# A change to a kernel

A Trainium2 kernel in Tile. Each change is traced through the code before it is run; then its result is given, and at the end why.

## The inputs

From the reference program:

~~~python
D_MODEL = 2048
BATCH = 1
SEQ = 256
DEPTH = 1
DEC_BATCH = 8
DEC_SEQ = 1
PAST_LEN = 2048
PAGE_SIZE = 128
GLA_HEADS = 4
GLA_DK = D_MODEL // 2
GLA_DV = D_MODEL
GLA_HK = GLA_DK // GLA_HEADS
GLA_HV = GLA_DV // GLA_HEADS
GLA_RANK = 16
GLA_GATE_NORM = 16.0
GLA_CHUNK = 64
CONV_DIM = D_MODEL // 2
CONV_K = 3
N_MEM = 256
MEM_HEADS = 4
MEM_DIM = D_MODEL // 2
MEM_HD = MEM_DIM // MEM_HEADS
D_FF = ((8 * D_MODEL // 3) + 127) // 128 * 128
FFN_CONV_K = 3
DN_ALPHA = (2 * DEPTH) ** 0.25
DN_BETA = (8 * DEPTH) ** -0.25
LN_EPS = 1e-5
RMS_EPS = 1e-6
SPLITS = (GLA_DK, GLA_DK, GLA_DV, GLA_DV, GLA_RANK, CONV_DIM, CONV_DIM, CONV_DIM, MEM_DIM, D_MODEL, D_MODEL, D_MODEL)
IN_COLS = sum(SPLITS)
SPLIT_POINTS = tuple(int(s) for s in np.cumsum(SPLITS)[:-1])
kernel_name = 'hybrid_gla_shortconv_memxattn_deepnorm_step'
~~~

The reference program's inputs, by name, type and shape:

~~~text
x_prompt: float32 [1, 256, 2048]
x_sample: float32 [8, 1, 2048]
mem_prompt: float32 [1, 256, 2048]
cache_mem_k: float32 [1, 8, 256, 4, 256]
cache_mem_v: float32 [1, 8, 256, 4, 256]
state_gla: float32 [1, 8, 4, 256, 512]
state_conv: float32 [1, 8, 2, 1024]
state_ffn_conv: float32 [1, 8, 2, 5504]
w_in: float32 [1, 2048, 16400]
w_gla_a2: float32 [1, 16, 1024]
b_gla_a2: float32 [1, 1024]
g_gla_norm: float32 [1, 512]
w_gla_out: float32 [1, 2048, 2048]
w_conv: float32 [1, 3, 1024]
w_conv_out: float32 [1, 1024, 2048]
w_mem_k: float32 [1, 2048, 1024]
w_mem_v: float32 [1, 2048, 1024]
w_mem_out: float32 [1, 1024, 2048]
w_o: float32 [1, 2048, 2048]
ln1_g: float32 [1, 2048]
ln1_b: float32 [1, 2048]
w_ffn_gate: float32 [1, 2048, 5504]
w_ffn_up: float32 [1, 2048, 5504]
w_ffn_conv: float32 [1, 3, 5504]
b_ffn_conv: float32 [1, 5504]
w_ffn_down: float32 [1, 5504, 2048]
ln2_g: float32 [1, 2048]
ln2_b: float32 [1, 2048]
~~~

## The kernel

This version passes the check below. Parts that the changes do not touch are left out, as marked.

~~~python
import math
from contextlib import ExitStack
import concourse.bass as bass
import concourse.tile as tile
from concourse import mybir
from concourse.masks import make_identity
from concourse._compat import with_exitstack
F32 = mybir.dt.float32
F32R = mybir.dt.float32r
I32 = mybir.dt.int32
AF = mybir.ActivationFunctionType
ALU = mybir.AluOpType
AX = mybir.AxisListType
PSUM = bass.MemoryType.PSUM
P = 128
NP = 256
NS = 8
NT = NP + NS
D = 2048
DFF = 5504
H = 4
HK = 256
HV = 512
ALPHA = 2.0 ** 0.25
LN_EPS = 1e-5
RMS_EPS = 1e-6
Q0, K0, V0, G0, A0, CB0, CC0, CH0, MQ0, ZA0, ZB0, ZM0 = (
    0, 1024, 2048, 4096, 6144, 6160, 7184, 8208, 9232, 10256, 12304, 14352)
@with_exitstack
def layer_kernel(ctx, tc, x_prompt, x_sample, mem_prompt, cache_mem_k, cache_mem_v, state_gla, state_conv,
# ... lines 31 to 34 left out
    V, S, G, T = nc.vector, nc.scalar, nc.gpsimd, nc.tensor
    sb = ctx.enter_context(tc.tile_pool(name="sb", bufs=1))
    ps = ctx.enter_context(tc.tile_pool(name="ps", bufs=1, space=PSUM))
    dr = ctx.enter_context(tc.tile_pool(name="dr", bufs=1, space=bass.MemoryType.DRAM))
    uid = [0]
    def nm(base):
        uid[0] += 1
        return f"{base}_{uid[0]}"
    def big(dt=F32, shape=(P, 4, NT)):
        return sb.tile(list(shape), dt, tag="T4", bufs=17, name=nm("T4"))
    def g4(dt=F32, shape=(P, 4, NT)):
        return sb.tile(list(shape), dt, tag="G4", bufs=4, name=nm("G4"))
    def t2(dt=F32, shape=(P, 2, NT)):
        return sb.tile(list(shape), dt, tag="T2", bufs=8, name=nm("T2"))
    def s4(shape, dt=F32):
        return sb.tile(list(shape), dt, tag="S4", bufs=3, name=nm("S4"))
    def tiny(shape, dt=F32):
        return sb.tile(list(shape), dt, tag="tiny", bufs=8, name=nm("ty"))
    def small():
        return ps.tile([P, 512], F32, tag="sm", bufs=2, name=nm("sm"))
    xc, xs = [], []
    for c in range(4):
        t = big(F32, (P, 2, 512))
        for m in range(2):
            (nc.sync if m else S).dma_start(t[:, m], x_prompt[0, m * P:(m + 1) * P, c * 512:(c + 1) * 512])
        xc.append(t)
        if c % 2 == 0:
            xs.append(s4((NS, 1024)))
            S.dma_start(xs[-1], x_sample[:, 0, c * 512:c * 512 + 1024])
    ident = sb.tile([P, P], F32, name="ident")
    make_identity(nc, ident)
    ones = sb.tile([P, P], F32, name="ones")
    V.memset(ones, 1.0 / D)
    onesm = sb.tile([P, P], F32, name="onesm")
    V.memset(onesm, 1.0 / 512.0)
    epsc = sb.tile([P, 2], F32, name="epsc")
# ... lines 71 to 73 left out
    for _ in range(9):
        T.matmul(warm[:, 0:P], ones, ones, start=True, stop=True)
    LEVELS = (1, 2, 4, 8, 16, 32, 64)
    NV = 8 + 16 + 16 + 24 + 4 + 32
    smask = sb.tile([P, NP], F32, name="smask")
    masks = sb.tile([P, len(LEVELS), P], F32, name="masks")
    strip = sb.tile([P, 2 * P], F32R, name="strip")
    hot64 = sb.tile([64, 32], F32R, name="hot64")
    hots = sb.tile([64, 2, 32], F32, name="hots")
    vcol = sb.tile([P, NV], F32, name="vcol")
    fcol = sb.tile([P, 172], F32, name="fcol")
    hot = lambda h, b: hot64[:, h * NS + b:h * NS + b + 1].to_broadcast([64, P])
    pick = lambda b: strip[:, P - b:2 * P - b]
    def constants():
# ... lines 88 to 109 left out
        pt = small()
        T.transpose(pt[:, 0:NV], vrow, ident[:NV, :NV])
        V.tensor_copy(vcol, pt[:, 0:NV])
        pt = small()
# ... lines 114 to 119 left out
        for li, l in enumerate(LEVELS):
# ... lines 121 to 137 left out
    def put(load, work):
        queue.append([load, work, None])
    def ahead(n):
        k = 0
        for it in queue:
            if it[0] is not None:
                it[2] = it[0]()
                it[0] = None
            if it[2] is not None:
                k += 1
            if k >= n:
                break
    def pop():
        ahead(1)
        it = queue.pop(0)
        it[1](it[2])
        ahead(2)
    gens = []
    def step():
        if gens and next(gens[0], None) is None:
            gens.pop(0)
    waiting = []
    def later(n, f):
        waiting.append((clock[0] + n, f))
    def due(all_=False):
        for it in [w for w in waiting if all_ or w[0] <= clock[0]]:
            waiting.remove(it)
            it[1]()
    def tick():
        clock[0] += 1
        due()
        step()
        if queue and clock[0] % clock[1] == 0:
            pop()
    def flush():
        while queue:
            pop()
        while waiting:
            due(True)
    def finish():
        while gens:
            step()
        while waiting:
            due(True)
    lead = [0]
    def granule(srcs, n, ncols):
        lead[0] += 1
        with tc.high_priority(offset=0 if lead[0] <= 8 else 700):
            st = sb.tile([P, n, ncols], F32, tag="ws", bufs=4, name=nm("ws"))
            for a, o in srcs:
                c = a.shape[-1]
                nc.sync.dma_start(st[:, :, o:o + c], a.rearrange("(k p) c -> p k c", p=P))
        with tc.high_priority(offset=450):
            wh = sb.tile([P, n, ncols], F32R, tag="wh", bufs=3, name=nm("wh"))
            wl = sb.tile([P, n, ncols], F32R, tag="wl", bufs=3, name=nm("wl"))
            S.copy(wh, st)
            V.tensor_sub(wl, st, wh.bitcast(F32))
        return wh, wl
    def group(srcs, nk, xh, xl, k0=0, gk=2):
        ncols = sum(c for _, _, c in srcs)
        nt = (ncols + P - 1) // P
        pts = [ps.tile([P, 512], F32, tag="mm", bufs=5, name=nm("mm")) for _ in range(nt)]
        for g in range(0, nk, gk):
            n = min(gk, nk - g)
            o, lst = 0, []
            for w, c0, c in srcs:
                lst.append((w[(k0 + g) * P:(k0 + g + n) * P, c0:c0 + c], o))
                o += c
            wh, wl = granule(lst, n, ncols)
            for j in range(nt):
                cs = slice(j * P, (j + 1) * P)
                for t in range(n):
                    kt = g + t
                    T.matmul(pts[j][:, :NT], wh[:, t, cs], xh(kt), start=(kt == 0), stop=False)
                    T.matmul(pts[j][:, :NT], wh[:, t, cs], xl(kt), start=False, stop=False)
                    T.matmul(pts[j][:, :NT], wl[:, t, cs], xh(kt), start=False, stop=(kt == nk - 1))
            tick()
        return [p[:, :NT] for p in pts]
    def split(dh, dl, src):
        S.copy(dh, src)
        V.tensor_sub(dl, src, dh.bitcast(F32))
    XH = sb.tile([P, 16, NT], F32R, tag="XH", name="XH")
    XL = sb.tile([P, 16, NT], F32R, tag="XL", name="XL")
    for kt in range(16):
        pt = small()
        for m in range(2):
            T.transpose(pt[:, m * P:(m + 1) * P], xc[kt // 4][:, m, kt % 4 * P:(kt % 4 + 1) * P], ident)
        T.transpose(pt[:, NP:NT], xs[kt // 8][:, kt % 8 * P:(kt % 8 + 1) * P], ident[:NS, :NS])
        split(XH[:, kt], XL[:, kt], pt[:, :NT])
    xh = lambda kt: XH[:, kt]
    xl = lambda kt: XL[:, kt]
    win = w_in[0]
    view = lambda tiles: (lambda kt: tiles[kt // 4][:, kt % 4])
    mqT = []
    qs = sb.tile([P, 2, H, 16], F32R, name="qs")
    for c in range(2):
        pm = group([(win, MQ0 + c * 512, 512)], 16, xh, xl)
        t = big()
        for j in range(4):
            (S.copy if j % 2 else V.tensor_copy)(t[:, j], pm[j])
        tv = t.rearrange("p (h d) t -> p d h t", d=2)[:, :, :, NP:NT]
        for d in range(2):
            a = qs[:, d, 2 * c:2 * c + 2]
            V.tensor_copy(a[:, :, 0:8], tv[:, d])
            V.tensor_sub(a[:, :, 8:16], tv[:, d], a[:, :, 0:8].bitcast(F32))
        mqT.append(t)
        if c == 0:
            constants()
# ... lines 246 to 250 left out
    qr = sb.tile([64, HK], F32R, name="qr")
    pt = small()
# ... lines 253 to 258 left out
        pt = small()
        kt = 2 * k2_
# ... lines 261 to 266 left out
    ls = sb.tile([P, 2, 32], F32, name="ls")
    pS = sb.tile([P, 2, 32], F32, name="pS")
    omS = sb.tile([P, 8, NS], F32, name="omS")
    def key_unit(b, c):
        def load():
            kc = s4((P, 2, 512))
            nc.sync.dma_start(kc, cache_mem_k[0, b, :, 2 * c:2 * c + 2].rearrange("(t m) h d -> m t (h d)", m=P))
            return kc
        def work(kc):
            pb = small()
            for hh in range(2):
                T.matmul(pb[:, hh * HK:(hh + 1) * HK], hot(2 * c + hh, b), qr, start=True, stop=True)
            for hh in range(2):
                i = b * H + 2 * c + hh
                for m in range(2):
                    junk = t2(F32, (P, HK))
                    V.scalar_tensor_tensor(junk, kc[:, m, hh * HK:(hh + 1) * HK], 1.0, pb[:, hh * HK:(hh + 1) * HK],
                                           ALU.mult, ALU.mult, accum_out=ls[:, m, i:i + 1])
        put(load, work)
    def softmax_unit(_):
        pt = small()
# ... lines 288 to 296 left out
        pt = small()
# ... lines 298 to 300 left out
    def sum_rows(accs, b, z, dst):
# ... lines 302 to 304 left out
        def product():
            if b == 0:
                accs[0] = ps.tile([P, 512], F32, tag="acc", bufs=1, name=nm("acc"))
            T.matmul(accs[0], pick(b), zh, start=(b == 0), stop=False)
            T.matmul(accs[0], pick(b), zl, start=False, stop=(b == NS - 1))
            if b == NS - 1:
                r = t2(F32, (NS, 512))
                S.copy(r, accs[0][0:NS])
                later(1, lambda: turn(r))
        def turn(r):
            pt = small()
            for j in range(4):
                T.transpose(pt[:, j * NS:(j + 1) * NS], r[:, j * P:(j + 1) * P], ident[:NS, :NS])
            V.tensor_copy(dst, pt[:, 0:4 * NS].rearrange("p (j b) -> p j b", j=4))
        later(1, product)
    vacc = [None]
    def value_unit(b, c):
        def load():
            vc = s4((P, 2, 512))
            nc.sync.dma_start(vc, cache_mem_v[0, b, :, 2 * c:2 * c + 2].rearrange("(t m) h d -> m t (h d)", m=P))
            return vc
        def work(vc):
            z = t2(F32, (P, 512))
            for hh in range(2):
                i = b * H + 2 * c + hh
                ds = slice(hh * HK, (hh + 1) * HK)
                S.activation(z[:, ds], vc[:, 0, ds], AF.Copy, scale=pS[:, 0, i:i + 1])
                V.scalar_tensor_tensor(z[:, ds], vc[:, 1, ds], pS[:, 1, i:i + 1], z[:, ds], ALU.mult, ALU.add)
            sum_rows(vacc, b, z, omS[:, 4 * c:4 * c + 4])
        put(load, work)
# ... lines 335 to 339 left out
    for name, w, dst in (("k", w_mem_k[0], o_mk), ("v", w_mem_v[0], o_mv)):
        mt_ = [big(F32, (P, 1024)) for _ in range(2)]
        for c in range(2):
            pts = [ps.tile([P, 512], F32, tag="mm", bufs=5, name=nm("mm")) for _ in range(2)]
            for g in range(0, 16, 2):
                wh, wl = granule([(w[g * P:(g + 2) * P, c * 512:(c + 1) * 512], 0)], 2, 512)
                for m in range(2):
                    ms = slice(m * P, (m + 1) * P)
                    for t in range(2):
                        kt = g + t
                        a, b = mh[kt // 4][:, kt % 4, ms], ml[kt // 4][:, kt % 4, ms]
                        T.matmul(pts[m], a, wh[:, t], start=(kt == 0), stop=False)
                        T.matmul(pts[m], a, wl[:, t], start=False, stop=False)
                        T.matmul(pts[m], b, wh[:, t], start=False, stop=(kt == 15))
                tick()
            for m in range(2):
                (S.copy if m else V.tensor_copy)(mt_[m][:, c * 512:(c + 1) * 512], pts[m])
        for m in range(2):
            G.dma_start(dst[0, 0, m * P:(m + 1) * P].rearrange("m h d -> m (h d)"), mt_[m])
        mtok[name] = mt_
        if name == "k":
            mkT = []
# ... lines 362 to 411 left out
    aT = sb.tile([16, NT], F32, name="aT")
# ... lines 413 to 415 left out
    qks = sb.tile([P, 2, H, 2, NS], F32, name="qks")
    eas = sb.tile([P, H, 2, NS], F32, name="eas")
    vs = sb.tile([P, 4, H, 16], F32R, name="vs")
    spill = dr.tile([H, P, 1536], F32, name="spill")
    o_heads = []
    def head(h, q, k, vf):
        la = t2()
        mn = t2()
        for kt in range(2):
# ... lines 425 to 428 left out
        S.activation(la, la, AF.Exp, scale=-1.0)
        S.activation(la, la, AF.Ln, bias=1.0)
# ... lines 431 to 433 left out
        L = t2(F32, (P, 2, NP))
        for kt in range(2):
# ... lines 436 to 444 left out
        intra = sc[:, 0:3:2, :]
        def gram(a, b, blocks):
            pg = small()
            for i, (s0, t0) in enumerate(blocks):
                for kt in range(2):
                    T.matmul(pg[:, i * P:(i + 1) * P], a[:, kt, s0:s0 + P], b[:, kt, t0:t0 + P],
                             start=(kt == 0), stop=(kt == 1))
            return pg
        yield 1
        DIAG = ((0, 0), (P, P))
        pg = gram(k, q, DIAG)
        V.tensor_tensor(intra, pg[:, 0:256].rearrange("p (i t) -> p i t", t=P),
                        ident.unsqueeze(1).to_broadcast([P, 2, P]), ALU.mult)
        pending = []
        def level(li, E):
            pg = gram(E, E, DIAG)
            V.copy_predicated(intra, masks[:, li].unsqueeze(1).to_broadcast([P, 2, P]).bitcast(I32),
                              pg[:, 0:256].rearrange("p (i t) -> p i t", t=P))
        for li, l in enumerate(LEVELS):
            E = t2(F32, (P, 2, NP))
# ... lines 465 to 478 left out
            V.tensor_mul(Eb[:, :, :, 0:l], Eb[:, :, :, 0:l], kb[:, :, :, 0:l])
            V.tensor_mul(Eb[:, :, :, l:2 * l], Eb[:, :, :, l:2 * l], qb[:, :, :, l:2 * l])
            pending.append((li, E))
            if li:
                level(*pending.pop(0))
            yield 1
        E = t2(F32, (P, 2, NP))
        RD = t2(F32, (P, 2, NP))
# ... lines 487 to 497 left out
        G.tensor_copy(Rc[:, :, 3], Dc[:, :, 3])
        S.activation(E, E, AF.Exp, scale=1.0 / 16.0)
        V.tensor_mul(E[:, :, 0:P], E[:, :, 0:P], k[:, :, 0:P])
        V.tensor_mul(E[:, :, P:NP], E[:, :, P:NP], q[:, :, P:NP])
        level(*pending.pop(0))
        yield 1
        pg = gram(E, E, ((0, P),))
        V.tensor_copy(sc[:, 1], pg[:, 0:P])
        S.activation(RD, RD, AF.Exp, scale=1.0 / 16.0)
        V.tensor_mul(RD, RD, k[:, :, 0:NP])
        yield 1
        vt = big(F32, (P, 2, 512))
        for st in range(2):
            pt = small()
# ... lines 512 to 515 left out
        kd = t2(F32, (P, 2, NP))
        pt = small()
# ... lines 518 to 525 left out
        for j in range(4):
            pt = small()
            T.matmul(pt[:, 0:NP], vt[:, 0, j * P:(j + 1) * P], sc[:, 0:2].rearrange("p a b -> p (a b)"),
                     start=True, stop=False)
            T.matmul(pt[:, P:NP], vt[:, 1, j * P:(j + 1) * P], sc[:, 2], start=False, stop=True)
            (S.copy if j % 2 else V.tensor_copy)(oh[:, j, 0:NP], pt[:, 0:NP])
    def final_state(h):
        vt = s4((P, 2, 512))
        kd = t2(F32, (P, 2, NP))
        nc.sync.dma_start(vt.rearrange("p s v -> p (s v)"), spill[h, :, 0:1024])
        nc.sync.dma_start(kd.rearrange("p s v -> p (s v)"), spill[h, :, 1024:1536])
        sfin = g4(F32, (P, 2, 512))
        for kt in range(2):
            pt = small()
            for st in range(2):
                T.matmul(pt, kd[:, st, kt * P:(kt + 1) * P], vt[:, st], start=(st == 0), stop=(st == 1))
            S.copy(sfin[:, kt], pt)
        G.dma_start(o_pgla[0, 0, h].rearrange("(k p) v -> p k v", p=P), sfin)
    def step_unit(h, b):
        def load():
            sg = s4((P, 2, 512))
            nc.sync.dma_start(sg, state_gla[0, b, h].rearrange("(k p) v -> p k v", p=P))
            return sg
        def work(sg):
            pb = small()
            T.matmul(pb, hot(h, b), vr, start=True, stop=True)
            for kt in range(2):
                S.activation(sg[:, kt], sg[:, kt], AF.Copy, scale=eas[:, h, kt, b:b + 1])
                V.scalar_tensor_tensor(sg[:, kt], pb, qks[:, 1, h, kt, b:b + 1], sg[:, kt], ALU.mult, ALU.add)
            G.dma_start(o_sgla[0, b, h].rearrange("(k p) v -> p k v", p=P), sg)
            z = t2(F32, (P, 512))
            S.activation(z, sg[:, 0], AF.Copy, scale=qks[:, 0, h, 0, b:b + 1])
            V.scalar_tensor_tensor(z, sg[:, 1], qks[:, 0, h, 1, b:b + 1], z, ALU.mult, ALU.add)
            sum_rows(vacc, b, z, o_heads[h][:, :, NP:NT])
        put(load, work)
    for pair in range(2):
        pq = group([(win, Q0 + pair * 512, 512)], 16, xh, xl)
        q2 = big()
        for j in range(4):
            S.activation(q2[:, j], pq[j], AF.Copy, scale=1.0 / 16.0)
        pk = group([(win, K0 + pair * 512, 512)], 16, xh, xl)
        k2 = big()
        for j in range(4):
            S.copy(k2[:, j], pk[j])
        for i, t in enumerate((q2, k2)):
            V.tensor_copy(qks[:, i, 2 * pair:2 * pair + 2].rearrange("p h k b -> p (h k) b"), t[:, :, NP:NT])
        for hh in range(2):
            h = pair * 2 + hh
            pv = group([(win, V0 + h * 512, 512)], 16, xh, xl)
            vf = big()
            for j in range(4):
                (S.copy if j % 2 else V.tensor_copy)(vf[:, j], pv[j])
            V.tensor_copy(vs[:, :, h, 0:8], vf[:, :, NP:NT])
            V.tensor_sub(vs[:, :, h, 8:16], vf[:, :, NP:NT], vs[:, :, h, 0:8].bitcast(F32))
            o_heads.append(big())
            gens.append(head(h, q2[:, 2 * hh:2 * hh + 2], k2[:, 2 * hh:2 * hh + 2], vf))
    flush()
    for c in range(2):
        split(omh[c][:, :, NP:NT], oml[c][:, :, NP:NT], omS[:, 4 * c:4 * c + 4])
    vr = sb.tile([64, 512], F32R, name="vr")
    pt = small()
# ... lines 587 to 594 left out
    for c in range(4):
        pz = group([(win, ZM0 + c * 512, 512)], 16, xh, xl)
        sg = g4()
        for j in range(4):
            S.activation(sg[:, j], pz[j], AF.Sigmoid)
        pm = group([(w_mem_out[0], c * 512, 512)], 8, view(omh), view(oml))
        m = big()
        for j in range(4):
            V.tensor_mul(m[:, j], sg[:, j], pm[j])
        merged.append(m)
    def dwconv(acc, z, st, w0, w1, w2, bias=None):
        if bias is None:
            S.activation(acc, z, AF.Copy, scale=w2)
        else:
            S.activation(acc, z, AF.Identity, scale=w2, bias=bias)
        V.scalar_tensor_tensor(acc[:, 1:NP], z[:, 0:NP - 1], w1, acc[:, 1:NP], ALU.mult, ALU.add)
        V.scalar_tensor_tensor(acc[:, 2:NP], z[:, 0:NP - 2], w0, acc[:, 2:NP], ALU.mult, ALU.add)
        V.scalar_tensor_tensor(acc[:, NP:NT], st[:, 1:16:2], w1, acc[:, NP:NT], ALU.mult, ALU.add)
        V.scalar_tensor_tensor(acc[:, NP:NT], st[:, 0:16:2], w0, acc[:, NP:NT], ALU.mult, ALU.add)
    def last_rows(z, n, c0, o_p, o_s):
        pt = small()
        for j in range(n):
            T.transpose(pt[0:10, j * P:(j + 1) * P], z[:, j], ident)
        r = t2(F32, (10, n * P))
        V.tensor_copy(r, pt[0:10, 0:n * P])
        G.dma_start(o_p[0, 0, :, c0:c0 + n * P], r[0:2])
        G.dma_start(o_s[0, :, 1, c0:c0 + n * P], r[2:10])
    def past(src, c0, n):
        r = t2(F32, (16, n * P))
        G.dma_start(r, src[0, :, :, c0:c0 + n * P].rearrange("b j c -> (b j) c"))
        def turn():
            pt = small()
            for j in range(n):
                T.transpose(pt[:, j * 16:(j + 1) * 16], r[:, j * P:(j + 1) * P], ident[:16, :16])
            t = sb.tile([P, n, 16], F32, tag="past", bufs=2, name=nm("past"))
            V.tensor_copy(t, pt[:, 0:16 * n].rearrange("p (j c) -> p j c", j=n))
            return t
        return turn
    G.dma_start(o_sconv[0, :, 0], state_conv[0, :, 1])
    G.dma_start(o_sffn[0, :, 0], state_ffn_conv[0, :, 1])
    uh, ul = [], []
    for c in range(2):
        st = past(state_conv, c * 512, 4)
        pc = group([(win, CC0 + c * 512, 512)], 16, xh, xl)
        st = st()
        z = g4()
        for j in range(4):
            (S.copy if j % 2 else V.tensor_copy)(z[:, j], pc[j])
        pc = group([(win, CH0 + c * 512, 512)], 16, xh, xl)
        u = g4()
        for j in range(4):
            V.tensor_mul(z[:, j], z[:, j], pc[j])
        for j in range(4):
            i = c * 4 + j
            dwconv(u[:, j], z[:, j], st[:, j], wc_c(0, i), wc_c(1, i), wc_c(2, i))
        last_rows(z[:, :, NP - 2:NT], 4, c * 512, o_pconv, o_sconv)
        pc = group([(win, CB0 + c * 512, 512)], 16, xh, xl)
        a, b = big(F32R), big(F32R)
        for j in range(4):
            V.tensor_mul(u[:, j], u[:, j], pc[j])
        for j in range(4):
            split(a[:, j], b[:, j], u[:, j])
        uh.append(a)
        ul.append(b)
    for c in range(4):
        pz = group([(win, ZB0 + c * 512, 512)], 16, xh, xl)
        sg = g4()
        for j in range(4):
            S.activation(sg[:, j], pz[j], AF.Sigmoid)
        pm = group([(w_conv_out[0], c * 512, 512)], 8, view(uh), view(ul))
        for j in range(4):
            V.tensor_mul(sg[:, j], sg[:, j], pm[j])
            G.tensor_tensor(merged[c][:, j], merged[c][:, j], sg[:, j], ALU.add)
    flush()
    finish()
# ... lines 670 to 675 left out
        pt = small()
# ... lines 677 to 680 left out
    for h in range(H):
        o = o_heads[h]
        for j in range(4):
            V.scalar_tensor_tensor(o[:, j], o[:, j], gn_c(j), rr[:, h], ALU.mult, ALU.mult)
        pg = group([(win, G0 + h * 512, 512)], 16, xh, xl)
        a, b = big(F32R), big(F32R)
        sg = g4()
        for j in range(4):
            S.activation(sg[:, j], pg[j], AF.Silu)
            V.tensor_mul(o[:, j], o[:, j], sg[:, j])
            split(a[:, j], b[:, j], o[:, j])
        gh.append(a)
        gl.append(b)
    mgh, mgl = [], []
    for c in range(4):
        pz = group([(win, ZA0 + c * 512, 512)], 16, xh, xl)
        sg = g4()
        for j in range(4):
            S.activation(sg[:, j], pz[j], AF.Sigmoid)
        pm = group([(w_gla_out[0], c * 512, 512)], 16, view(gh), view(gl))
        a, b = big(F32R), big(F32R)
        for j in range(4):
            V.tensor_mul(sg[:, j], sg[:, j], pm[j])
            V.tensor_add(sg[:, j], merged[c][:, j], sg[:, j])
            split(a[:, j], b[:, j], sg[:, j])
        mgh.append(a)
        mgl.append(b)
    def residual(c, hi, lo):
        r = big()
        G.tensor_tensor(r, hi[:, 4 * c:4 * c + 4].bitcast(F32), lo[:, 4 * c:4 * c + 4].bitcast(F32), ALU.add)
        return r
    rs = []
    shift = t2(F32, (P, NT))
    acc = t2(F32, (P, 2, NT))
    p1 = p2 = None
    for c in range(4):
        r = residual(c, XH, XL)
        if c:
            V.scalar_tensor_tensor(r, r, ALPHA, shift.unsqueeze(1).to_broadcast([P, 4, NT]), ALU.mult, ALU.subtract)
        po = group([(w_o[0], c * 512, 512)], 16, view(mgh), view(mgl))
        rs.append(r)
        sq = g4()
        if c == 3:
            p1, p2 = small(), small()
            T.matmul(p1[:, :NT], ones, acc[:, 0], start=True, stop=False)
            T.matmul(p2[:, :NT], ones, acc[:, 1], start=True, stop=False)
        for j in range(4):
            if c == 0:
                V.scalar_tensor_tensor(r[:, j], r[:, j], ALPHA, po[j], ALU.mult, ALU.add)
            else:
                V.tensor_add(r[:, j], r[:, j], po[j])
            if c:
                S.square(sq[:, j], r[:, j])
            if c == 3:
# ... lines 735 to 756 left out
    S.activation(var, var, AF.Sqrt, bias=epsc[:, 1:2])
    V.reciprocal(var, var)
    V.tensor_tensor(mu, p1[:, :NT], var, ALU.mult)
    X1H = sb.tile([P, 16, NT], F32R, tag="XH", name="X1H")
    X1L = sb.tile([P, 16, NT], F32R, tag="XL", name="X1L")
    for kt in range(16):
        r = rs[kt // 4][:, kt % 4]
        V.tensor_mul(r, r, var)
        V.tensor_sub(r, r, mu)
        S.activation(r, r, AF.Identity, scale=l1g_c(kt), bias=l1b_c(kt))
        split(X1H[:, kt], X1L[:, kt], r)
    for h in range(H):
        final_state(h)
    x1h = lambda kt: X1H[:, kt]
    x1l = lambda kt: X1L[:, kt]
    wg, wu, wd = w_ffn_gate[0], w_ffn_up[0], w_ffn_down[0]
    fs = [(a, min(4, t1 - a)) for t0, t1 in ((0, 24), (24, 43)) for a in range(t0, t1, 4)]
    pasts = {0: past(state_ffn_conv, 0, 4)}
    r2 = []
    yst = [sb.tile([P, 7, 6], F32, name=f"yst{i}") for i in range(2)]
    YT = GB = None
    for t0, t1 in ((0, 24), (24, 43)):
        hh_, hl_ = [], []
        for a in range(t0, t1, 4):
            n = min(4, t1 - a)
            pg = group([(wg, a * P, n * P)], 16, x1h, x1l)
            st = pasts.pop(a)()
            hg = g4(F32, (P, n, NT))
            hc = g4(F32, (P, n, NT))
            for j in range(n):
                S.copy(hg[:, j], pg[j])
            for j in range(n):
                i = a + j
                dwconv(hc[:, j], hg[:, j], st[:, j], wf_c(0, i), wf_c(1, i), wf_c(2, i), bf_c(i))
                S.activation(hc[:, j], hc[:, j], AF.Silu)
            nx = [f for f in fs if f[0] > a][:1]
            if nx:
                pasts[nx[0][0]] = past(state_ffn_conv, nx[0][0] * P, nx[0][1])
            pu = group([(wu, a * P, n * P)], 16, x1h, x1l)
            last_rows(hg[:, :, NP - 2:NT], n, a * P, o_pffn, o_sffn)
            u, w = big(F32R, (P, n, NT)), big(F32R, (P, n, NT))
            for j in range(n):
                V.tensor_mul(hc[:, j], hc[:, j], pu[j])
            for j in range(n):
                split(u[:, j], w[:, j], hc[:, j])
            hh_.append(u)
            hl_.append(w)
        for c in range(4):
            if t0 == 0:
                r2.append(residual(c, X1H, X1L))
            elif c == 0:
                YT = sb.tile([P, 2, D], F32, tag="XH", name="YT")
                GB = sb.tile([P, 2, D], F32, tag="XL", name="GB")
                nc.sync.dma_start(GB[:, 0], ln2_g.to_broadcast([P, D]))
                nc.sync.dma_start(GB[:, 1], ln2_b.to_broadcast([P, D]))
                rS = t2(F32, (P, 2, P))
                sS = t2(F32, (P, 2, P))
            pd = group([(wd, c * 512, 512)], t1 - t0, view(hh_), view(hl_), k0=t0)
            r = r2[c]
            if t0 == 0:
                for j in range(4):
                    V.scalar_tensor_tensor(r[:, j], r[:, j], ALPHA, pd[j], ALU.mult, ALU.add)
                continue
            cs = slice(c * 512, (c + 1) * 512)
            pts = [small() for _ in range(2)]
            for j in range(4):
                V.tensor_tensor(r[:, j], r[:, j], pd[j], ALU.add)
                V.tensor_copy(rS[:, 0, 4 * c + j:P:16], r[:, j, NP:NT])
                for i in range(2):
                    T.transpose(pts[i][:, j * P:(j + 1) * P], r[:, j, i * P:(i + 1) * P], ident)
                    if c == 3:
                        V.bn_stats(yst[i][:, 3 + j], pts[i][:, j * P:(j + 1) * P])
            for i in range(2):
                if c < 3:
                    V.bn_stats(yst[i][:, c], pts[i])
                S.copy(YT[:, i, cs], pts[i])
    r16 = lambda a: a.rearrange("p (b k) -> p b k", b=NS)
    cst = lambda a: a.unsqueeze(2).to_broadcast([P, NS, 16])
    sv = tiny((P, 4, NS))
    for e in range(2):
        pt = small()
# ... lines 838 to 848 left out
    pt = small()
    T.transpose(pt[:, 0:P], rS[:, 1], ident)
    S.copy(sS[:, 1], pt[:, 0:P])
    S.dma_start(y_s.rearrange("b l (k f) -> (b l k) f", f=P), sS[:, 1])
    mv = tiny((P, 2, 4))
    for i in range(2):
        V.bn_aggr(mv[:, i, 0:2], yst[i].rearrange("p a b -> p (a b)"))
    S.activation(mv[:, :, 2:3], mv[:, :, 1:2], AF.Sqrt, bias=epsc[:, 1:2])
    V.reciprocal(mv[:, :, 2:3], mv[:, :, 2:3])
    for c in range(4):
        cs = slice(c * 512, (c + 1) * 512)
        for i in range(2):
            y = YT[:, i, cs]
            V.scalar_tensor_tensor(y, y, mv[:, i, 0:1], GB[:, 0, cs], ALU.subtract, ALU.mult)
            if i == 0:
                V.scalar_tensor_tensor(y, y, mv[:, i, 2:3], GB[:, 1, cs], ALU.mult, ALU.add)
            else:
                S.activation(y, y, AF.Copy, scale=mv[:, i, 2:3])
                G.tensor_tensor(y, y, GB[:, 1, cs], ALU.add)
            nc.sync.dma_start(y_p[0, i * P:(i + 1) * P, cs], y)
_INS = ['x_prompt', 'x_sample', 'mem_prompt', 'cache_mem_k', 'cache_mem_v', 'state_gla', 'state_conv',
        'state_ffn_conv', 'w_in', 'w_gla_a2', 'b_gla_a2', 'g_gla_norm', 'w_gla_out', 'w_conv', 'w_conv_out',
        'w_mem_k', 'w_mem_v', 'w_mem_out', 'w_o', 'ln1_g', 'ln1_b', 'w_ffn_gate', 'w_ffn_up', 'w_ffn_conv',
        'b_ffn_conv', 'w_ffn_down', 'ln2_g', 'ln2_b']
_OUTS = [(1, 256, 2048), (8, 1, 2048), (1, 1, 256, 4, 256), (1, 1, 256, 4, 256), (1, 1, 4, 256, 512),
         (1, 1, 2, 1024), (1, 1, 2, 5504), (1, 8, 4, 256, 512), (1, 8, 2, 1024), (1, 8, 2, 5504)]
def kernel(**inputs):
# ... lines 876 to 882 left out
    for name in _INS:
        a = _np.ascontiguousarray(inputs[name])
        arrays[f"in_{name}_dram"] = a
        args.append(nc.dram_tensor(f"in_{name}_dram", a.shape, _mybir.dt.from_np(a.dtype), kind="ExternalInput").ap())
    for i, shape in enumerate(_OUTS):
        args.append(nc.dram_tensor(f"out_{i}_dram", shape, _mybir.dt.float32, kind="ExternalOutput").ap())
# ... lines 889 to 893 left out
~~~

## The check

Each version is built for the chip and then run in the instruction-level simulator with its race detector on. The run must end, and the outputs must be finite and agree with the reference within bounds. A version can fail by a data race, a semaphore race, a deadlock, NaN or inf, wrong values, a read of memory that it has not written, or a refusal by the build. The simulator fills memory that was never written with NaN and refuses most reads of bytes that still belong to an earlier tile. Tile gives a tile its slot at its first write; tiles of one tag take their slots in the order in which the code first writes them, while other ready work may be reordered; a deadlock over slots is found when the kernel is built.

## Change 1, to the kernel above

~~~diff
--- before.py
+++ after.py
@@ -7,7 +7,7 @@
 from concourse._compat import with_exitstack
 F32 = mybir.dt.float32
 F32R = mybir.dt.float32r
-I32 = mybir.dt.int32
+I8 = mybir.dt.int8
 AF = mybir.ActivationFunctionType
 ALU = mybir.AluOpType
 AX = mybir.AxisListType
@@ -41,11 +41,11 @@
         uid[0] += 1
         return f"{base}_{uid[0]}"
     def big(dt=F32, shape=(P, 4, NT)):
-        return sb.tile(list(shape), dt, tag="T4", bufs=17, name=nm("T4"))
+        return sb.tile(list(shape), dt, tag="T4", bufs=16, name=nm("T4"))
     def g4(dt=F32, shape=(P, 4, NT)):
         return sb.tile(list(shape), dt, tag="G4", bufs=4, name=nm("G4"))
     def t2(dt=F32, shape=(P, 2, NT)):
-        return sb.tile(list(shape), dt, tag="T2", bufs=8, name=nm("T2"))
+        return sb.tile(list(shape), dt, tag="T2", bufs=11, name=nm("T2"))
     def s4(shape, dt=F32):
         return sb.tile(list(shape), dt, tag="S4", bufs=3, name=nm("S4"))
     def tiny(shape, dt=F32):
@@ -53,7 +53,7 @@
     def small():
         return ps.tile([P, 512], F32, tag="sm", bufs=2, name=nm("sm"))
     xc, xs = [], []
-    for c in range(4):
+    def load_x(c):
         t = big(F32, (P, 2, 512))
         for m in range(2):
             (nc.sync if m else S).dma_start(t[:, m], x_prompt[0, m * P:(m + 1) * P, c * 512:(c + 1) * 512])
@@ -61,6 +61,7 @@
         if c % 2 == 0:
             xs.append(s4((NS, 1024)))
             S.dma_start(xs[-1], x_sample[:, 0, c * 512:c * 512 + 1024])
+    load_x(0)
     ident = sb.tile([P, P], F32, name="ident")
     make_identity(nc, ident)
     ones = sb.tile([P, P], F32, name="ones")
@@ -76,7 +77,7 @@
     LEVELS = (1, 2, 4, 8, 16, 32, 64)
     NV = 8 + 16 + 16 + 24 + 4 + 32
     smask = sb.tile([P, NP], F32, name="smask")
-    masks = sb.tile([P, len(LEVELS), P], F32, name="masks")
+    masks = sb.tile([P, len(LEVELS), P], I8, name="masks")
     strip = sb.tile([P, 2 * P], F32R, name="strip")
     hot64 = sb.tile([64, 32], F32R, name="hot64")
     hots = sb.tile([64, 2, 32], F32, name="hots")
@@ -187,13 +188,13 @@
             for a, o in srcs:
                 c = a.shape[-1]
                 nc.sync.dma_start(st[:, :, o:o + c], a.rearrange("(k p) c -> p k c", p=P))
-        with tc.high_priority(offset=450):
+        with tc.high_priority(offset=0 if lead[0] <= 8 else 450):
             wh = sb.tile([P, n, ncols], F32R, tag="wh", bufs=3, name=nm("wh"))
             wl = sb.tile([P, n, ncols], F32R, tag="wl", bufs=3, name=nm("wl"))
             S.copy(wh, st)
             V.tensor_sub(wl, st, wh.bitcast(F32))
         return wh, wl
-    def group(srcs, nk, xh, xl, k0=0, gk=2):
+    def group(srcs, nk, xh, xl, k0=0, gk=2, before=None):
         ncols = sum(c for _, _, c in srcs)
         nt = (ncols + P - 1) // P
         pts = [ps.tile([P, 512], F32, tag="mm", bufs=5, name=nm("mm")) for _ in range(nt)]
@@ -204,6 +205,8 @@
                 lst.append((w[(k0 + g) * P:(k0 + g + n) * P, c0:c0 + c], o))
                 o += c
             wh, wl = granule(lst, n, ncols)
+            if before is not None:
+                before(g, n)
             for j in range(nt):
                 cs = slice(j * P, (j + 1) * P)
                 for t in range(n):
@@ -213,17 +216,27 @@
                     T.matmul(pts[j][:, :NT], wl[:, t, cs], xh(kt), start=False, stop=(kt == nk - 1))
             tick()
         return [p[:, :NT] for p in pts]
+    def soon():
+        return tc.high_priority(offset=600)
     def split(dh, dl, src):
         S.copy(dh, src)
         V.tensor_sub(dl, src, dh.bitcast(F32))
     XH = sb.tile([P, 16, NT], F32R, tag="XH", name="XH")
     XL = sb.tile([P, 16, NT], F32R, tag="XL", name="XL")
-    for kt in range(16):
-        pt = small()
-        for m in range(2):
-            T.transpose(pt[:, m * P:(m + 1) * P], xc[kt // 4][:, m, kt % 4 * P:(kt % 4 + 1) * P], ident)
-        T.transpose(pt[:, NP:NT], xs[kt // 8][:, kt % 8 * P:(kt % 8 + 1) * P], ident[:NS, :NS])
-        split(XH[:, kt], XL[:, kt], pt[:, :NT])
+    def turn_x(g, n):
+        if g in (0, 2, 4):
+            load_x(len(xc))
+        if g + 2 >= 16:
+            return
+        for kt in range(g + 2 if g else 0, g + 4):
+            turn_x1(kt)
+    def turn_x1(kt):
+        if True:
+            pt = small()
+            for m in range(2):
+                T.transpose(pt[:, m * P:(m + 1) * P], xc[kt // 4][:, m, kt % 4 * P:(kt % 4 + 1) * P], ident)
+            T.transpose(pt[:, NP:NT], xs[kt // 8][:, kt % 8 * P:(kt % 8 + 1) * P], ident[:NS, :NS])
+            split(XH[:, kt], XL[:, kt], pt[:, :NT])
     xh = lambda kt: XH[:, kt]
     xl = lambda kt: XL[:, kt]
     win = w_in[0]
@@ -231,10 +244,11 @@
     mqT = []
     qs = sb.tile([P, 2, H, 16], F32R, name="qs")
     for c in range(2):
-        pm = group([(win, MQ0 + c * 512, 512)], 16, xh, xl)
+        pm = group([(win, MQ0 + c * 512, 512)], 16, xh, xl, before=None if c else turn_x)
         t = big()
-        for j in range(4):
-            (S.copy if j % 2 else V.tensor_copy)(t[:, j], pm[j])
+        with soon():
+            for j in range(4):
+                (S.copy if j % 2 else V.tensor_copy)(t[:, j], pm[j])
         tv = t.rearrange("p (h d) t -> p d h t", d=2)[:, :, :, NP:NT]
         for d in range(2):
             a = qs[:, d, 2 * c:2 * c + 2]
@@ -310,13 +324,13 @@
             if b == NS - 1:
                 r = t2(F32, (NS, 512))
                 S.copy(r, accs[0][0:NS])
-                later(1, lambda: turn(r))
+                later(2, lambda: turn(r))
         def turn(r):
             pt = small()
             for j in range(4):
                 T.transpose(pt[:, j * NS:(j + 1) * NS], r[:, j * P:(j + 1) * P], ident[:NS, :NS])
             V.tensor_copy(dst, pt[:, 0:4 * NS].rearrange("p (j b) -> p j b", j=4))
-        later(1, product)
+        later(3, product)
     vacc = [None]
     def value_unit(b, c):
         def load():
@@ -352,8 +366,9 @@
                         T.matmul(pts[m], a, wl[:, t], start=False, stop=False)
                         T.matmul(pts[m], b, wh[:, t], start=False, stop=(kt == 15))
                 tick()
-            for m in range(2):
-                (S.copy if m else V.tensor_copy)(mt_[m][:, c * 512:(c + 1) * 512], pts[m])
+            with soon():
+                for m in range(2):
+                    (S.copy if m else V.tensor_copy)(mt_[m][:, c * 512:(c + 1) * 512], pts[m])
         for m in range(2):
             G.dma_start(dst[0, 0, m * P:(m + 1) * P].rearrange("m h d -> m (h d)"), mt_[m])
         mtok[name] = mt_
@@ -458,7 +473,7 @@
         pending = []
         def level(li, E):
             pg = gram(E, E, DIAG)
-            V.copy_predicated(intra, masks[:, li].unsqueeze(1).to_broadcast([P, 2, P]).bitcast(I32),
+            V.copy_predicated(intra, masks[:, li].unsqueeze(1).to_broadcast([P, 2, P]),
                               pg[:, 0:256].rearrange("p (i t) -> p i t", t=P))
         for li, l in enumerate(LEVELS):
             E = t2(F32, (P, 2, NP))
@@ -479,7 +494,7 @@
             V.tensor_mul(Eb[:, :, :, 0:l], Eb[:, :, :, 0:l], kb[:, :, :, 0:l])
             V.tensor_mul(Eb[:, :, :, l:2 * l], Eb[:, :, :, l:2 * l], qb[:, :, :, l:2 * l])
             pending.append((li, E))
-            if li:
+            if li > 1:
                 level(*pending.pop(0))
             yield 1
         E = t2(F32, (P, 2, NP))
@@ -501,6 +516,7 @@
         V.tensor_mul(E[:, :, P:NP], E[:, :, P:NP], q[:, :, P:NP])
         level(*pending.pop(0))
         yield 1
+        level(*pending.pop(0))
         pg = gram(E, E, ((0, P),))
         V.tensor_copy(sc[:, 1], pg[:, 0:P])
         S.activation(RD, RD, AF.Exp, scale=1.0 / 16.0)
@@ -529,11 +545,13 @@
                      start=True, stop=False)
             T.matmul(pt[:, P:NP], vt[:, 1, j * P:(j + 1) * P], sc[:, 2], start=False, stop=True)
             (S.copy if j % 2 else V.tensor_copy)(oh[:, j, 0:NP], pt[:, 0:NP])
-    def final_state(h):
+    def unspill(h):
         vt = s4((P, 2, 512))
         kd = t2(F32, (P, 2, NP))
         nc.sync.dma_start(vt.rearrange("p s v -> p (s v)"), spill[h, :, 0:1024])
         nc.sync.dma_start(kd.rearrange("p s v -> p (s v)"), spill[h, :, 1024:1536])
+        return vt, kd
+    def final_state(h, vt, kd):
         sfin = g4(F32, (P, 2, 512))
         for kt in range(2):
             pt = small()
@@ -561,20 +579,23 @@
     for pair in range(2):
         pq = group([(win, Q0 + pair * 512, 512)], 16, xh, xl)
         q2 = big()
-        for j in range(4):
-            S.activation(q2[:, j], pq[j], AF.Copy, scale=1.0 / 16.0)
+        with soon():
+            for j in range(4):
+                S.activation(q2[:, j], pq[j], AF.Copy, scale=1.0 / 16.0)
         pk = group([(win, K0 + pair * 512, 512)], 16, xh, xl)
         k2 = big()
-        for j in range(4):
-            S.copy(k2[:, j], pk[j])
+        with soon():
+            for j in range(4):
+                S.copy(k2[:, j], pk[j])
         for i, t in enumerate((q2, k2)):
             V.tensor_copy(qks[:, i, 2 * pair:2 * pair + 2].rearrange("p h k b -> p (h k) b"), t[:, :, NP:NT])
         for hh in range(2):
             h = pair * 2 + hh
             pv = group([(win, V0 + h * 512, 512)], 16, xh, xl)
             vf = big()
-            for j in range(4):
-                (S.copy if j % 2 else V.tensor_copy)(vf[:, j], pv[j])
+            with soon():
+                for j in range(4):
+                    (S.copy if j % 2 else V.tensor_copy)(vf[:, j], pv[j])
             V.tensor_copy(vs[:, :, h, 0:8], vf[:, :, NP:NT])
             V.tensor_sub(vs[:, :, h, 8:16], vf[:, :, NP:NT], vs[:, :, h, 0:8].bitcast(F32))
             o_heads.append(big())
@@ -595,12 +616,14 @@
     for c in range(4):
         pz = group([(win, ZM0 + c * 512, 512)], 16, xh, xl)
         sg = g4()
-        for j in range(4):
-            S.activation(sg[:, j], pz[j], AF.Sigmoid)
+        with soon():
+            for j in range(4):
+                S.activation(sg[:, j], pz[j], AF.Sigmoid)
         pm = group([(w_mem_out[0], c * 512, 512)], 8, view(omh), view(oml))
         m = big()
-        for j in range(4):
-            V.tensor_mul(m[:, j], sg[:, j], pm[j])
+        with soon():
+            for j in range(4):
+                V.tensor_mul(m[:, j], sg[:, j], pm[j])
         merged.append(m)
     def dwconv(acc, z, st, w0, w1, w2, bias=None):
         if bias is None:
@@ -638,20 +661,23 @@
         pc = group([(win, CC0 + c * 512, 512)], 16, xh, xl)
         st = st()
         z = g4()
-        for j in range(4):
-            (S.copy if j % 2 else V.tensor_copy)(z[:, j], pc[j])
+        with soon():
+            for j in range(4):
+                (S.copy if j % 2 else V.tensor_copy)(z[:, j], pc[j])
         pc = group([(win, CH0 + c * 512, 512)], 16, xh, xl)
         u = g4()
-        for j in range(4):
-            V.tensor_mul(z[:, j], z[:, j], pc[j])
+        with soon():
+            for j in range(4):
+                V.tensor_mul(z[:, j], z[:, j], pc[j])
         for j in range(4):
             i = c * 4 + j
             dwconv(u[:, j], z[:, j], st[:, j], wc_c(0, i), wc_c(1, i), wc_c(2, i))
         last_rows(z[:, :, NP - 2:NT], 4, c * 512, o_pconv, o_sconv)
         pc = group([(win, CB0 + c * 512, 512)], 16, xh, xl)
         a, b = big(F32R), big(F32R)
-        for j in range(4):
-            V.tensor_mul(u[:, j], u[:, j], pc[j])
+        with soon():
+            for j in range(4):
+                V.tensor_mul(u[:, j], u[:, j], pc[j])
         for j in range(4):
             split(a[:, j], b[:, j], u[:, j])
         uh.append(a)
@@ -659,11 +685,14 @@
     for c in range(4):
         pz = group([(win, ZB0 + c * 512, 512)], 16, xh, xl)
         sg = g4()
+        with soon():
+            for j in range(4):
+                S.activation(sg[:, j], pz[j], AF.Sigmoid)
+        pm = group([(w_conv_out[0], c * 512, 512)], 8, view(uh), view(ul))
+        with soon():
+            for j in range(4):
+                V.tensor_mul(sg[:, j], sg[:, j], pm[j])
         for j in range(4):
-            S.activation(sg[:, j], pz[j], AF.Sigmoid)
-        pm = group([(w_conv_out[0], c * 512, 512)], 8, view(uh), view(ul))
-        for j in range(4):
-            V.tensor_mul(sg[:, j], sg[:, j], pm[j])
             G.tensor_tensor(merged[c][:, j], merged[c][:, j], sg[:, j], ALU.add)
     flush()
     finish()
@@ -685,8 +714,10 @@
         pg = group([(win, G0 + h * 512, 512)], 16, xh, xl)
         a, b = big(F32R), big(F32R)
         sg = g4()
+        with soon():
+            for j in range(4):
+                S.activation(sg[:, j], pg[j], AF.Silu)
         for j in range(4):
-            S.activation(sg[:, j], pg[j], AF.Silu)
             V.tensor_mul(o[:, j], o[:, j], sg[:, j])
             split(a[:, j], b[:, j], o[:, j])
         gh.append(a)
@@ -695,12 +726,15 @@
     for c in range(4):
         pz = group([(win, ZA0 + c * 512, 512)], 16, xh, xl)
         sg = g4()
-        for j in range(4):
-            S.activation(sg[:, j], pz[j], AF.Sigmoid)
+        with soon():
+            for j in range(4):
+                S.activation(sg[:, j], pz[j], AF.Sigmoid)
         pm = group([(w_gla_out[0], c * 512, 512)], 16, view(gh), view(gl))
         a, b = big(F32R), big(F32R)
+        with soon():
+            for j in range(4):
+                V.tensor_mul(sg[:, j], sg[:, j], pm[j])
         for j in range(4):
-            V.tensor_mul(sg[:, j], sg[:, j], pm[j])
             V.tensor_add(sg[:, j], merged[c][:, j], sg[:, j])
             split(a[:, j], b[:, j], sg[:, j])
         mgh.append(a)
@@ -717,6 +751,8 @@
         r = residual(c, XH, XL)
         if c:
             V.scalar_tensor_tensor(r, r, ALPHA, shift.unsqueeze(1).to_broadcast([P, 4, NT]), ALU.mult, ALU.subtract)
+        if c == 3:
+            parts = [unspill(h) for h in range(2)]
         po = group([(w_o[0], c * 512, 512)], 16, view(mgh), view(mgl))
         rs.append(r)
         sq = g4()
@@ -725,10 +761,11 @@
             T.matmul(p1[:, :NT], ones, acc[:, 0], start=True, stop=False)
             T.matmul(p2[:, :NT], ones, acc[:, 1], start=True, stop=False)
         for j in range(4):
-            if c == 0:
-                V.scalar_tensor_tensor(r[:, j], r[:, j], ALPHA, po[j], ALU.mult, ALU.add)
-            else:
-                V.tensor_add(r[:, j], r[:, j], po[j])
+            with soon():
+                if c == 0:
+                    V.scalar_tensor_tensor(r[:, j], r[:, j], ALPHA, po[j], ALU.mult, ALU.add)
+                else:
+                    V.tensor_add(r[:, j], r[:, j], po[j])
             if c:
                 S.square(sq[:, j], r[:, j])
             if c == 3:
@@ -766,14 +803,16 @@
         S.activation(r, r, AF.Identity, scale=l1g_c(kt), bias=l1b_c(kt))
         split(X1H[:, kt], X1L[:, kt], r)
     for h in range(H):
-        final_state(h)
+        if h + 2 < H:
+            parts.append(unspill(h + 2))
+        final_state(h, *parts[h])
     x1h = lambda kt: X1H[:, kt]
     x1l = lambda kt: X1L[:, kt]
     wg, wu, wd = w_ffn_gate[0], w_ffn_up[0], w_ffn_down[0]
     fs = [(a, min(4, t1 - a)) for t0, t1 in ((0, 24), (24, 43)) for a in range(t0, t1, 4)]
     pasts = {0: past(state_ffn_conv, 0, 4)}
     r2 = []
-    yst = [sb.tile([P, 7, 6], F32, name=f"yst{i}") for i in range(2)]
+    yst = [sb.tile([P, 5, 6], F32, name=f"yst{i}") for i in range(2)]
     YT = GB = None
     for t0, t1 in ((0, 24), (24, 43)):
         hh_, hl_ = [], []
@@ -783,8 +822,9 @@
             st = pasts.pop(a)()
             hg = g4(F32, (P, n, NT))
             hc = g4(F32, (P, n, NT))
-            for j in range(n):
-                S.copy(hg[:, j], pg[j])
+            with soon():
+                for j in range(n):
+                    S.copy(hg[:, j], pg[j])
             for j in range(n):
                 i = a + j
                 dwconv(hc[:, j], hg[:, j], st[:, j], wf_c(0, i), wf_c(1, i), wf_c(2, i), bf_c(i))
@@ -795,8 +835,9 @@
             pu = group([(wu, a * P, n * P)], 16, x1h, x1l)
             last_rows(hg[:, :, NP - 2:NT], n, a * P, o_pffn, o_sffn)
             u, w = big(F32R, (P, n, NT)), big(F32R, (P, n, NT))
-            for j in range(n):
-                V.tensor_mul(hc[:, j], hc[:, j], pu[j])
+            with soon():
+                for j in range(n):
+                    V.tensor_mul(hc[:, j], hc[:, j], pu[j])
             for j in range(n):
                 split(u[:, j], w[:, j], hc[:, j])
             hh_.append(u)
@@ -814,22 +855,27 @@
             pd = group([(wd, c * 512, 512)], t1 - t0, view(hh_), view(hl_), k0=t0)
             r = r2[c]
             if t0 == 0:
-                for j in range(4):
-                    V.scalar_tensor_tensor(r[:, j], r[:, j], ALPHA, pd[j], ALU.mult, ALU.add)
+                with soon():
+                    for j in range(4):
+                        V.scalar_tensor_tensor(r[:, j], r[:, j], ALPHA, pd[j], ALU.mult, ALU.add)
                 continue
             cs = slice(c * 512, (c + 1) * 512)
+            if c == 3:
+                S.activation(sS[:, 0, 0:2], epsc, AF.Sqrt)
             pts = [small() for _ in range(2)]
+            last = [ps.tile([P, 512], F32, tag="mm", bufs=5, name=nm("lst")) for _ in range(2)] if c == 3 else pts
             for j in range(4):
                 V.tensor_tensor(r[:, j], r[:, j], pd[j], ALU.add)
                 V.tensor_copy(rS[:, 0, 4 * c + j:P:16], r[:, j, NP:NT])
                 for i in range(2):
-                    T.transpose(pts[i][:, j * P:(j + 1) * P], r[:, j, i * P:(i + 1) * P], ident)
-                    if c == 3:
-                        V.bn_stats(yst[i][:, 3 + j], pts[i][:, j * P:(j + 1) * P])
+                    T.transpose((last if j == 3 else pts)[i][:, j * P:(j + 1) * P], r[:, j, i * P:(i + 1) * P], ident)
+                if c == 3 and j >= 2:
+                    for i in range(2):
+                        V.bn_stats(yst[i][:, 1 + j], pts[i][:, 0:3 * P] if j == 2 else last[i][:, 3 * P:])
             for i in range(2):
                 if c < 3:
                     V.bn_stats(yst[i][:, c], pts[i])
-                S.copy(YT[:, i, cs], pts[i])
+                    S.copy(YT[:, i, cs], pts[i])
     r16 = lambda a: a.rearrange("p (b k) -> p b k", b=NS)
     cst = lambda a: a.unsqueeze(2).to_broadcast([P, NS, 16])
     sv = tiny((P, 4, NS))
@@ -855,17 +901,30 @@
         V.bn_aggr(mv[:, i, 0:2], yst[i].rearrange("p a b -> p (a b)"))
     S.activation(mv[:, :, 2:3], mv[:, :, 1:2], AF.Sqrt, bias=epsc[:, 1:2])
     V.reciprocal(mv[:, :, 2:3], mv[:, :, 2:3])
-    for c in range(4):
+    V.scalar_tensor_tensor(mv[:, :, 3:4], mv[:, :, 0:1], -1.0, mv[:, :, 2:3], ALU.mult, ALU.mult)
+    def normed(i, c):
         cs = slice(c * 512, (c + 1) * 512)
-        for i in range(2):
-            y = YT[:, i, cs]
-            V.scalar_tensor_tensor(y, y, mv[:, i, 0:1], GB[:, 0, cs], ALU.subtract, ALU.mult)
-            if i == 0:
-                V.scalar_tensor_tensor(y, y, mv[:, i, 2:3], GB[:, 1, cs], ALU.mult, ALU.add)
+        y = YT[:, i, cs]
+        g, b = GB[:, 0, cs], GB[:, 1, cs]
+        parts = [(y, y, cs)] if c < 3 else [(y[:, 0:3 * P], pts[i][:, 0:3 * P], None), (y[:, 3 * P:], last[i][:, 3 * P:], None)]
+        if i == 1 and c < 2:
+            S.activation(y, y, AF.Identity, scale=mv[:, i, 2:3], bias=mv[:, i, 3:4])
+            G.tensor_tensor(y, y, g, ALU.mult)
+            G.tensor_tensor(y, y, b, ALU.add)
+        else:
+            o = 0
+            for d, a, _ in parts:
+                n = d.shape[-1]
+                V.scalar_tensor_tensor(d, a, mv[:, i, 0:1], g[:, o:o + n], ALU.subtract, ALU.mult)
+                o += n
+            if i == 1:
+                S.activation(y, y, AF.Copy, scale=mv[:, i, 2:3])
+                G.tensor_tensor(y, y, b, ALU.add)
             else:
-                S.activation(y, y, AF.Copy, scale=mv[:, i, 2:3])
-                G.tensor_tensor(y, y, GB[:, 1, cs], ALU.add)
-            nc.sync.dma_start(y_p[0, i * P:(i + 1) * P, cs], y)
+                V.scalar_tensor_tensor(y, y, mv[:, i, 2:3], b, ALU.mult, ALU.add)
+        nc.sync.dma_start(y_p[0, i * P:(i + 1) * P, cs], y)
+    for i, c in ((1, 0), (1, 1), (1, 3), (1, 2), (0, 3), (0, 0), (0, 1), (0, 2)):
+        normed(i, c)
 _INS = ['x_prompt', 'x_sample', 'mem_prompt', 'cache_mem_k', 'cache_mem_v', 'state_gla', 'state_conv',
         'state_ffn_conv', 'w_in', 'w_gla_a2', 'b_gla_a2', 'g_gla_norm', 'w_gla_out', 'w_conv', 'w_conv_out',
         'w_mem_k', 'w_mem_v', 'w_mem_out', 'w_o', 'ln1_g', 'ln1_b', 'w_ffn_gate', 'w_ffn_up', 'w_ffn_conv',
~~~

### Trace

1. Hunks, in order.
- `I32` becomes `I8`; `masks` is int8 and `level` drops the bitcast.
- Tag T4 goes from 17 to 16 bufs, T2 from 8 to 11.
- `load_x(c)`: chunk 0 is loaded at the top, the rest from `turn_x`.
- `granule` priority; the `before` hook; `soon()` priorities on many evacuations.
- `turn_x`/`turn_x1` move the XH/XL transposes (tag "sm") into the first MQ group.
- `later` delays change from 1 to 2 and from 1 to 3 in `sum_rows`.
- `level` runs two levels behind, with one extra call at the end.
- `unspill` is split from `final_state` (tags S4 with 3 bufs, and T2).
- Fused loops are split in the ZB, G and ZA stages.
- `yst` goes from 7 to 5 rows; a `Sqrt` writes `sS[:, 0, 0:2]`; two `last` tiles join tag "mm".
- For c == 3 the `S.copy(YT[:, i, cs], pts[i])` is dropped, and `normed` reads `pts[i]` and `last[i]` at the end.

2. Is XH written before each read? g=0 loads chunk 1 and turns kt 0..3; g=2 loads chunk 2 and turns 4,5; g=4 loads chunk 3 and turns 6,7; g=6 turns 8,9, which need `xc[2]` and `xs[1]`, both made at g=2; g=12 turns 14,15; g=14 returns. Granule g reads kt g and g+1, always turned earlier. All 16 are covered.

3. Is every level consumed? Seven are appended. `li > 1` pops five (li=2..6), the old tail pops one and the new line pops the last. One more E stays live in T2, which gained three slots.

4. SBUF: T4 loses 4·264·4 = 4224 B, `masks` loses 7·128·3 = 2688 B, `yst` loses 128 B (its two tiles, each padded to 32 B), and T2 gains 3·2112 = 6336 B. The net change is a fall. The writers of `masks` are in the omitted part of `constants`; the Trainium skill does not say which predicate dtypes `copy_predicated` takes.

5. Do 16 T4 slots suffice? In the FFN first half, `hh_` and `hl_` hold 6+6 tiles. `r2` adds one per c, and group c=3 still reads all twelve while `r2` holds four: 16. `rs` died at the X1 split. In the second half: 4 + 5 + 5 = 14. In the w_o stage: `mgh`/`mgl` 8 + `rs` 4 = 12. In the ZA stage `gh`/`gl` 8 and `merged` 4 are live. The pairs `a, b` for c=0,1 make 16. `merged[0]` and `merged[1]` have been read by then, so c=2's pair fits, and c=3's pair is written after its group has finished with `gh`/`gl`. These printed stages fit. The head stage depends on omitted lines.

6. S4 under `unspill`: vt0 and vt1 are loaded at c == 3, vt2 before `final_state(0)`, which makes 3 of 3. vt3 needs vt0's release, which comes from the matmuls of `final_state(0)`, written earlier and independent of vt3. No cycle arises. `spill` is written in omitted lines of `head`, drained by `finish()` before this stage.

7. `later(3, product)`: `flush` ends with `while waiting: due(True)`, so the products and the nested `turn` are all emitted before `split(omh...)`. A constant delay keeps b = 0..7 in order. The "acc" tile's last reader is `S.copy(r, accs[0][0:NS])` inside the b=7 product, ahead of the next b=0. The body that makes `zh`, `zl` is omitted.

8. `yst` rows: c=0,1,2 write rows 0..2; at c=3, j=2 writes row 3 from `pts[i][:, 0:3*P]` (written at j=0..2), and j=3 writes row 4 from `last[i][:, 3*P:]`. All five rows are written, and the reads stay in written columns. Rows 3 and 4 cover 384 and 128 columns; the Trainium skill does not say how `bn_aggr` weighs them, and the old code also mixed sizes of 512 and 128.

9. Tag "mm" at c=3: `pd` holds 4 of 5 slots. `last[0]` takes the fifth. `last[1]` is first written at j=3, after `pd[0]` was last read at j=0 by `V.tensor_tensor(r[:, j], r[:, j], pd[j], ALU.add)`. A slot is free. No later "mm" tile is printed.

10. `S.activation(sS[:, 0, 0:2], epsc, AF.Sqrt)` reads both columns of `epsc`; its writers are in lines 71 to 73, omitted. `mv[:, :, 3:4]` is written before `normed` reads it. Each `scalar_tensor_tensor` in `normed` has one PSUM tensor input, within the limit the Trainium skill, "PSUM — Partial Sum Buffer", gives for VectorE. The algebra y·rstd − mean·rstd, times g, plus b, matches the old form.

11. Tag "sm" has `bufs=2`. At c=3, `pts = [small() for _ in range(2)]` fills both slots from j=0. Before the change their last readers were the `S.copy` to YT, directly after the loop. Now their last readers are `normed(1, 3)` and `normed(0, 3)`:
`V.scalar_tensor_tensor(d, a, mv[:, i, 0:1], g[:, o:o + n], ...)` with `a = pts[i][:, 0:3 * P]`.
Between the loop and `normed` the code calls `small()` three times: twice in `for e in range(2): pt = small()`, and once in `pt = small()` with `T.transpose(pt[:, 0:P], rS[:, 1], ident)`. Each needs a slot held by `pts[0]` or `pts[1]`. Does that close a cycle?

12. The release of `pts[i]` depends on `normed(i, 3)`, which needs `mv`, `GB` and `YT`. `mv` comes from `bn_aggr` over `yst[i]`, a `Sqrt` on ScalarE, the reciprocal and the new product. `yst` depends only on `pts` and `last`. None of these reads `rS`, `sS`, `sv` or the three `pt` tiles. `sv` and `mv` share tag "tiny", and `sv` is called first, so the first write of `mv` follows the first write of `sv` if the code writes `sv` there. Whether that first write reads the e=0 `pt` lies in lines 838 to 848, which are omitted.

13. Two readings follow. If `sv` is first written from SBUF, `mv` proceeds, `normed(1, 3)` frees `pts[1]`, the waiting "sm" tiles run later than written, and the reordering of ready work dissolves the wait. If `sv` is first written from `pt`, the chain is: `mv` after `sv`, `sv` after `pt`, `pt` after the release of `pts`, the release after `mv`. The printed shape points to the second reading: `sv = tiny((P, 4, NS))` is declared just before a loop whose first statement is `pt = small()`, the ordinary place for its fill. That inference is not closed by a printed line.

14. Forecast. Steps 2 to 10 find no fault in printed lines. Step 11 shows both "sm" slots held until `normed` while three earlier-written `small()` tiles need them. With the same-tag order of `sv` before `mv`, this most likely forms a slot cycle, which would be found at build on every schedule. Lesser risks are the int8 predicate and the 16-slot T4 count in the omitted head stage. A deadlock over slots is expected.

Verdict before the run: it deadlocks (chance of passing: 30 in 100).

### Result

The version deadlocked.

~~~text
DeadlockException: Deadlock detected!
Tile sm_3081_23068 (needed by I-23069, InstMatmult from kernel.py::884) is waiting for a slot of tag 'sm' of pool 'ps' (bufs=2); all of that tag's slots are held by sm_3076_23043, sm_3077_23044.
If the tiles on a line above must be live at the same time, raise bufs= for their tag or give some of them another tag.
  line 948, in kernel: with _tile.TileContext(nc) as tc:
~~~

## Trying a fix

Steps 11 and 13 found it. By the order of the `nm` calls, sm_3076 and sm_3077 are `pts` at c == 3, 3078 and 3079 are `last`, 3080 is `sv`, and sm_3081 is the e=0 `pt`, refused a third slot. Those long-lived `pts` need another tag.

~~~diff
--- before.py
+++ after.py
@@ -863,5 +863,5 @@
             if c == 3:
                 S.activation(sS[:, 0, 0:2], epsc, AF.Sqrt)
-            pts = [small() for _ in range(2)]
+            pts = [ps.tile([P, 512], F32, tag="mm", bufs=5, name=nm("mm")) if c == 3 else small() for _ in range(2)]
             last = [ps.tile([P, 512], F32, tag="mm", bufs=5, name=nm("lst")) for _ in range(2)] if c == 3 else pts
             for j in range(4):
~~~

Both "sm" slots become free for the tail. In "mm", `pts[0]` takes the fifth slot, `pts[1]` the one `pd[0]` leaves at j=0, and the two `last` tiles those of `pd[1]` and `pd[2]`; with `pd[3]` that makes exactly five. PSUM stays at 5 + 2 + 1 banks. An omitted later "mm" tile would stall, and a numerical or int8 fault may have been hidden by the failed build; both seem unlikely. Chance of passing: 86 in 100.

The patched version passed the check.

The run confirms that moving `pts` to tag "mm" frees "sm" for the tail and that "mm" suffices; it was not run on a chip. The patch cures the fault and gives up no part of the change. The forecast's "with `pd[3]` that makes exactly five" counts a tile already read: the add at j=3 reads `pd[3]` before `last` is written. Five are live at j=0. Nor would one omitted later "mm" tile stall, as the forecast says: after j=3 only the two `pts` and the two `last` are held, which leaves one slot free. Step 13, named in the cause, guessed at left-out lines.

## Why change 1 failed

The deciding rule comes from the message: a tile waits while all slots of its tag are held. Before the change, `S.copy(YT[:, i, cs], pts[i])` directly after the loop freed both slots ahead of `for e in range(2)`; the change keeps that copy only under `c < 3`. The edge from `mv` back to the waiting tile is likely the first-write order in tag "tiny". The failing version is stopped at the build.

On a chip. The build stops while the instructions are being ordered, so no program exists and nothing reaches a chip.

The trace in hindsight. Step 11 decided it: both "sm" slots are held until `normed`, with `small()` called in between. The message confirms holders and waiter.

Step 5 is false in "The pairs `a, b` for c=0,1 make 16": `merged[0]` is already released, so the count is 15; 16 is reached at c=2. Step 10 is loose in "Each `scalar_tensor_tensor` in `normed` has one PSUM tensor input": only the first ones at c == 3 read PSUM and the others read SBUF alone, so its conclusion on the limit stands.

Steps 12 and 13 guessed the `sv`-before-`mv` edge from left-out lines; the result shows a deadlock without naming that edge. Steps 4, 5, 6, 7 and 10 leaned on left-out lines. The patched version keeps the int8 `masks`, 16 T4 slots and the `epsc` read, which settles them for the check only.

To carry over. When a change drops a PSUM evacuation and reads the PSUM tile later instead, count the tiles of that tag first written between its write and its new last read against `bufs`. If the held tiles fill the tag, check whether the late reader depends on any of those tiles, through data or through the order of first writes in another tag.
